# A hybrid SSD and gated-linear-attention layer with gated output projections

A Trainium2 kernel in Tile, and a series of changes to it. Each change is traced through the code, then its result is given.

The first phase walks blocks of 512 tokens in four chunks of 128. Projections and scans are generators, and `step` advances together all that were passed to `begin`, so their instructions interleave. Fp32 operands are split into F32R high and low parts, and `accum` spends three matmuls on each product into PSUM. The second phase runs gate, branch and output stages, each built from seven block products per pair with pre-added operands. Tile derives semaphores and slot releases from the recorded accesses, while `manual_schedule` keeps PE and SP in code order.

## The inputs

The reference program's inputs, by name, type and shape:

~~~text
x: float32 [1, 2048, 1024]
meta_tokens: float32 [16, 1024]
norm_w: float32 [1, 1024]
w_in: float32 [1, 1024, 8224]
conv_w: float32 [1, 4, 2048]
conv_b: float32 [1, 2048]
dt_bias: float32 [1, 16]
a_log: float32 [1, 16]
d_skip: float32 [1, 16]
ssd_norm_w: float32 [1, 1024]
gla_gate_w2: float32 [1, 16, 512]
gla_gate_b: float32 [1, 512]
gla_norm_w: float32 [1, 256]
w_branch: float32 [1, 2, 1024, 1024]
w_out: float32 [1, 1024, 1024]
final_norm_w: float32 [1024]
~~~

## The kernel

This version passes the check below. Parts that the changes do not touch are left out, as marked.

~~~python
from contextlib import ExitStack, nullcontext
import concourse.bass as bass
import concourse.tile as tile
from concourse import mybir
from concourse._compat import with_exitstack
F32 = mybir.dt.float32
F32R = mybir.dt.float32r
BF16 = mybir.dt.bfloat16
U8 = mybir.dt.uint8
AF = mybir.ActivationFunctionType
ALU = mybir.AluOpType
P = 128
D = 1024
KT = 8
META = 16
BLK = 512
NCH = BLK // P
SG = 4
GH = 4
NH = 16
EPS = 1e-6
NWR = 4
NSQ = 5
NT4 = 5
NACT = 8
NC1 = 6
SPINS = (28, 3, 5)
LEVELS = (64, 32, 16, 8, 4, 2)
NMSK = len(LEVELS) + 1
QSCALE = 128.0 ** -0.5
ITEMP = 1.0 / 16.0
T_SSD = 0
T_GLA = 16
T_GATE = 32
@with_exitstack
def trunk_kernel(ctx: ExitStack, tc: tile.TileContext, xm, xmt, w_feat, w_tok, w_zm, w_br, w_o,
# ... lines 37 to 41 left out
    def mk(pool, shape, dt, tag, **kw):
        cnt[0] += 1
        return pool.tile(shape, dt, tag=tag, name=f"{tag}_{cnt[0]}", **kw)
    base = ctx.enter_context(tc.tile_pool(name="base", bufs=1))
    wdram = ctx.enter_context(tc.tile_pool(name="wdram", bufs=1, space=bass.MemoryType.DRAM))
    dpool = ctx.enter_context(tc.tile_pool(name="dpool", bufs=2, space=bass.MemoryType.DRAM))
    mhalf = base.tile([P, 4], F32, name="mhalf")
    cst = base.tile([P, 4, P], F32, name="cst")
    hgw = base.tile([P, 2], F32, name="hgw")
    end_ot = base.tile([P, NCH, 256], F32, name="end_ot")
    end_gs = [base.tile([P, BLK], F32, name=f"end_g{j}") for j in range(2)]
    nc.vector.memset(mhalf, -0.5)
    def left(name):
        return wdram.tile([P, BLK], F32, tag=name, name=name, bufs=1)
    u_left = [[left(f"u_{b}_{kt}") for kt in range(KT)] for b in range(nblk)]
    y_left = [[[left(f"y{n}_{b}_{kt}") for kt in range(KT)] for b in range(nblk)] for n in range(2)]
    HB = BLK // 2
    UNIT = 2 * BLK
# ... lines 60 to 78 left out
    def late_store(dst, src, lag=1):
        stores.setdefault(step_no[0] + lag, []).append((dst, src))
    def new_sums(name):
        return [[wdram.tile([P, 2, BLK], F32, tag=f"{name}_t{i}_{j}", name=f"{name}_t{i}_{j}", bufs=1)
                 for j in range(4)] for i in range(2)]
    def braw_u(s):
        return lambda k, t: u_left[2 * s + t][k]
    def braw_y(n, s):
        return lambda k, t: y_left[n][2 * s + t][k]
    def braw_o(k, t):
        return w_o[t, :, k * BLK:(k + 1) * BLK]
# ... lines 90 to 102 left out
    outer = ctx.enter_context(tc.tile_pool(name="outer", bufs=1))
    first = ExitStack()
    early = first.enter_context(tc.tile_pool(name="early", bufs=2))
    upools = [outer, first.enter_context(tc.tile_pool(name="upool1", bufs=1))]
    wpool = first.enter_context(tc.tile_pool(name="wpool", bufs=3))
    bpool = first.enter_context(tc.tile_pool(name="bpool", bufs=1))
    wk = first.enter_context(tc.tile_pool(name="wk", bufs=2))
    sm = first.enter_context(tc.tile_pool(name="sm", bufs=4))
    const = first.enter_context(tc.tile_pool(name="const", bufs=1))
    pj = first.enter_context(tc.tile_pool(name="pj", bufs=3, space=bass.MemoryType.PSUM))
    pt = first.enter_context(tc.tile_pool(name="pt", bufs=3, space=bass.MemoryType.PSUM))
    pc = first.enter_context(tc.tile_pool(name="pc", bufs=2, space=bass.MemoryType.PSUM))
    def bank(pool, tag):
        return mk(pool, [P, 512], F32, tag)
# ... lines 117 to 119 left out
    pv = const.tile([P, 118], F32, name="pv")
# ... lines 121 to 127 left out
    ones_r = const.tile([P, P], F32R, name="ones_r")
# ... lines 129 to 133 left out
    def spin(n):
        for _ in range(n):
            nc.tensor.matmul(spin_bank[:, :P], ones_t, ones_t, start=True, stop=True)
    s_ssd = const.tile([P, SG, 256], F32, name="s_ssd")
    s_gla = const.tile([P, GH, 256], F32, name="s_gla")
    tails = const.tile([P, 16, 3], F32, name="tails")
# ... lines 140 to 142 left out
    def load_w(key, src, low=None):
# ... lines 144 to 150 left out
        else:
# ... lines 152 to 156 left out
            def low_part():
                (nc.gpsimd if low is None else nc.vector).tensor_tensor(hl[:, 1], raw, hl[:, 0].bitcast(F32),
                                                                        op=ALU.subtract)
                unsaved.append((kept[key], hl.bitcast(F32)))
            kept[key] = wdram.tile([P, 2, n], F32, tag="k_" + key, name="k_" + key, bufs=1)
# ... lines 162 to 166 left out
    def save(n):
        while len(unsaved) > n:
            nc.sync.dma_start(*unsaved.pop(0))
    def accum(ps, stat, mov, first, last, **kw):
        (sh, sl), (mh, ml) = stat, mov
        nc.tensor.matmul(ps, sh, mh, start=first, stop=False, **kw)
        nc.tensor.matmul(ps, sh, ml, start=False, stop=False, **kw)
        nc.tensor.matmul(ps, sl, mh, start=False, stop=last, **kw)
    def proj_feat(key, src, segs, moving, halves=range(2), pss=None):
        pss = pss or [bank(pj, "pj") for _ in segs]
        for half in halves:
            h, lo = load_w(f"{key}_{half}", src[:, half * 512:(half + 1) * 512])
            for k4 in range(4):
                kt = half * 4 + k4
                cs = slice(k4 * P, (k4 + 1) * P)
                for ps, (a, n) in zip(pss, segs):
                    accum(ps[:, :n], (h[:, cs], lo[:, cs]), moving(kt, a, n), kt == 0, kt == KT - 1)
        return pss
# ... lines 185 to 205 left out
    def halves_of(pool, tag):
        bks = [bank(pool, tag) for _ in range(2)]
        return bks, [(i // 2, bks[i // 2][:, i % 2 * 256:(i % 2 + 1) * 256]) for i in range(4)]
    def rstd_of(ssq, n, scale):
        r = mk(sm, [P, 4], F32, "rstd")
        nc.vector.tensor_scalar(r[:, :n], ssq, scale, EPS, op0=ALU.mult, op1=ALU.add)
        nc.gpsimd.tensor_tensor(r[:, :n], r[:, :n], mhalf[:, :n], op=ALU.pow)
        return r
    def split(h, lo, src):
        nc.scalar.activation(h, src, AF.Copy)
        nc.vector.tensor_tensor(lo, src, h.bitcast(F32), op=ALU.subtract)
    u_stores = []
    u_pools_taken = []
    def u_pair(tt):
        pair = mk(upools[len(u_pools_taken) % 2], [P, 2, KT * (META + BLK)], F32R, "u")[:, :, :KT * tt]
        u_pools_taken.append(tt)
        return [pair[:, i].rearrange("p (k t) -> p k t", k=KT) for i in range(2)]
    def scale_u(kt, xk, rbc):
        nc.vector.scalar_tensor_tensor(xk, xk, norm_w[:, kt:kt + 1], rbc, op0=ALU.mult, op1=ALU.mult)
    def to_u(b, kt, xk, uh, ul):
        m0 = 0 if b else META
        nc.scalar.activation(uh[:, kt, :m0 + BLK], xk, AF.Copy)
        if b:
            nc.scalar.dma_start(u_left[b][kt], xk[:, m0:])
        else:
            u_stores.append((u_left[b][kt], xk[:, m0:]))
        nc.vector.tensor_tensor(ul[:, kt, :m0 + BLK], xk, uh[:, kt, :m0 + BLK].bitcast(F32), op=ALU.subtract)
# ... lines 233 to 289 left out
        def fetch(src):
            xt = mk(early, [P, META + BLK], F32, "acc", bufs=4)[:, :BLK]
            nc.sync.dma_start(xt, src)
            return xt
        def fetch_rows(c):
            r0 = row0 + c * P
            return [fetch(xm[r0:r0 + P, i * BLK:(i + 1) * BLK]) for i in range(2)]
        def rows_rstd(xts, n):
            ss = mk(sm, [P, 1], F32, "ss")
            s2 = mk(sm, [P, 2], F32, "ss2")
            for i, xt in enumerate(xts):
                nc.scalar.activation(xt, xt, AF.Square, accum_out=s2[:, i:i + 1])
            nc.vector.tensor_tensor(ss, s2[:, 0:1], s2[:, 1:2], op=ALU.add)
            r = mk(sm, [P, 1], F32, "rs1")
            nc.vector.tensor_scalar(r[:n], ss[:n], 1.0 / D, EPS, op0=ALU.mult, op1=ALU.add)
            nc.gpsimd.tensor_tensor(r[:n], r[:n], mhalf[:n, 0:1], op=ALU.pow)
            return r
# ... lines 307 to 329 left out
    def fetch_u(b):
        next_u[b] = yield from load_u(b)
    with tc.manual_schedule(engines={mybir.EngineType.Activation, mybir.EngineType.DVE,
# ... lines 333 to 335 left out
        hv = const.tile([P, 2, NH], F32, name="hv")
        nc.sync.dma_start(hv, hvec)
        hcw = const.tile([P, 16, 4], F32, name="hcw")
        nc.vector.tensor_scalar(hcw, conv_w, 0.5, None, op0=ALU.mult)
        hcb = const.tile([P, 16], F32, name="hcb")
        nc.vector.tensor_scalar(hcb, conv_b, 0.5, None, op0=ALU.mult)
        hsw = const.tile([P, 8], F32, name="hsw")
        nc.vector.tensor_scalar(hsw, ssd_w, 0.5, None, op0=ALU.mult)
        nc.vector.tensor_scalar(hgw, gla_w, 0.5, None, op0=ALU.mult)
        nega = const.tile([P, NH], F32, name="nega")
# ... lines 346 to 350 left out
        w2 = const.tile([48, 512], F32R, name="w2")
        nc.scalar.activation(w2, w2r, AF.Copy)
        nc.vector.tensor_tensor(w2[32:48], w2r[32:48], w2[32:48].bitcast(F32), op=ALU.subtract)
        msk = const.tile([P, NMSK, P], U8, name="msk")
# ... lines 355 to 359 left out
    def new_block(b, u):
# ... lines 361 to 370 left out
        for nm in ("tkd", "tkc", "ntc", "wde", "ecu", "dec"):
            setattr(o, nm, mk(bpool, [P, 5, NH], F32, nm, bufs=1))
        o.cumd = mk(dpool, [NH, BLK], F32, "cumd")
        o.g_all = mk(bpool, [P, GH, META + BLK], F32, "g_all")
        o.both = None
        if o.m0:
            o.both = mk(early, [P, KT, 2 * META], F32R, "both", bufs=1)
            for i in range(2):
                nc.gpsimd.tensor_copy(o.both[:, :, i * META:(i + 1) * META], u[i][:, :, :META].bitcast(F32))
        o.alr = mk(bpool, [P, 5, 48], F32, "alr")
        o.mov = lambda kt, a, n: tuple(t[:, kt, a:a + n] for t in u)
        return o
    def dt_chain(o, psd):
        m0, nck, ci0 = o.m0, o.nck, o.ci0
        tkd, tkc, wde, ecu, dec = o.tkd, o.tkc, o.wde, o.ecu, o.dec
        def t80(tag):
            return mk(sm, [P, 5, NH], F32, tag, bufs=1)[:, :nck]
        x = t80("dx")
        for i in range(nck):
            nc.vector.tensor_tensor(x[:, i], psd[i][:, 256:272], hv[:, 0], op=ALU.add)
            nc.scalar.activation(
                o.alr[:, i].rearrange("p (r c) -> p r c", c=16),
                psd[i][:, 272:288].unsqueeze(1).to_broadcast([P, 3, 16]), AF.Copy)
        e = t80("de")
        nc.scalar.activation(e, x, AF.Abs)
        nc.scalar.activation(e, e, AF.Exp, scale=-1.0)
        w1 = t80("dw")
        nc.vector.tensor_scalar(w1, e, 1.0, None, op0=ALU.add)
# ... lines 399 to 403 left out
        nc.vector.scalar_tensor_tensor(dt, x, 0.0, ln, op0=ALU.max, op1=ALU.add)
        nc.vector.tensor_tensor(x, dt, nega.unsqueeze(1).to_broadcast([P, nck, NH]), op=ALU.mult)
        yield
        ps = bank(pt, "pt")
        nc.tensor.matmul(ps[:, :nck * NH], tri, x.rearrange("p c h -> p (c h)"), start=True, stop=True)
        nc.vector.tensor_copy(tkc[:, :nck].rearrange("p c h -> p (c h)"), ps[:, :nck * NH])
        nc.vector.tensor_scalar(o.ntc[:, :nck], tkc[:, :nck], -1.0, None, op0=ALU.mult)
        ps = bank(pt, "pt")
        if m0:
            nc.tensor.matmul(ps[:, :NH], ones[:META], x[:META, 0], start=True, stop=True)
        nc.tensor.matmul(ps[:, ci0 * NH:nck * NH], ones, x[:, ci0:].rearrange("p c h -> p (c h)"),
                         start=True, stop=True)
        psv = ps[:, :nck * NH].rearrange("p (c h) -> p c h", h=NH)
        nc.scalar.activation(dec[:, :nck], psv, AF.Exp)
        nc.vector.tensor_tensor(wde[:, :nck], psv, tkc[:, :nck], op=ALU.subtract)
        nc.vector.tensor_scalar(wde[:, :nck], wde[:, :nck], 0.0, None, op0=ALU.min)
        nc.scalar.activation(wde[:, :nck], wde[:, :nck], AF.Exp)
        nc.vector.tensor_tensor(wde[:, :nck], wde[:, :nck], dt, op=ALU.mult)
        nc.scalar.activation(ecu[:, :nck], tkc[:, :nck], AF.Exp)
        yield
        ps = bank(pt, "pt")
        for c in range(NCH):
            nc.tensor.transpose(ps[:NH, c * P:(c + 1) * P], tkc[:, ci0 + c], ident)
        cr = mk(early, [P, 3 + META + BLK], F32, "cin")[:NH, :BLK]
        nc.scalar.activation(cr, ps[:NH], AF.Copy)
        nc.scalar.dma_start(o.cumd, cr)
    def gates(o):
        m0, tt, chunks, g_all = o.m0, o.tt, o.chunks, o.g_all
        ast = mk(wk, [P, META + BLK], F32R, "act", bufs=NACT)[:48, :tt]
        for a, n in ([(0, META), (m0, BLK)] if m0 else [(0, BLK)]):
            ps = bank(pt, "pt")
            for i, (ca, cn) in enumerate(chunks):
                if a <= ca < a + n:
                    nc.tensor.transpose(ps[:48, ca - a:ca - a + cn], o.alr[:cn, i], ident[:cn, :cn])
            nc.scalar.activation(ast[:, a:a + n], ps[:48, :n], AF.Copy)
            nc.vector.tensor_tensor(ast[:32, a:a + n], ps[:32, :n], ast[:32, a:a + n].bitcast(F32),
                                    op=ALU.subtract)
            nc.scalar.activation(ast[:16, a:a + n], ps[:16, :n], AF.Copy)
        yield
        for h2 in range(0, GH, 2):
            gmt = mk(wk, [P, 2, META + BLK], F32, "tok4", bufs=NT4)
            for h in (h2, h2 + 1):
                gm = gmt[:, h % 2, :tt]
                gb = gate_b[:, h:h + 1]
                for i, (a, n) in enumerate(o.segs_all):
                    ps = bank(*((pt, "pt") if i else (pj, "pj")))
                    nc.tensor.matmul(ps[:, :n], w2[:, h * P:(h + 1) * P], ast[:, a:a + n],
                                     start=True, stop=True)
                    nc.vector.tensor_scalar(gm[:, a:a + n], ps[:, :n], gb, 0.0, op0=ALU.add, op1=ALU.min)
                    nc.scalar.activation(g_all[:, h, a:a + n], ps[:, :n], AF.Abs, bias=gb)
            ga = g_all[:, h2:h2 + 2, :tt]
            nc.scalar.activation(ga, ga, AF.Exp, scale=-1.0)
            nc.scalar.activation(ga, ga, AF.Ln, bias=1.0)
            yield
            for h in (h2, h2 + 1):
                nc.vector.tensor_tensor(gmt[:, h % 2, :tt], gmt[:, h % 2, :tt], g_all[:, h, :tt], op=ALU.subtract)
                for a, n in chunks:
                    nc.vector.tensor_tensor_scan(g_all[:, h, a:a + n], ones[:, :n], gmt[:, h % 2, a:a + n], 0.0,
                                                 op0=ALU.mult, op1=ALU.add)
                yield
    def ssd_proj(o, g):
        m0, tt = o.m0, o.tt
        feats = []
        zs = mk(wk, [P, NCH, 256], F32, "tok4", bufs=NT4)
# ... lines 468 to 476 left out
        for ps, dst in done:
            nc.scalar.activation(dst, ps, AF.Tanh, scale=0.5)
            nc.vector.scalar_tensor_tensor(dst, dst, 1.0, ps, op0=ALU.add, op1=ALU.mult)
        yield
# ... lines 481 to 501 left out
    def fetch_cb(o, g, c):
        cbs[g, c] = cb = mk(early, [P, 4, P], F32, "cb", bufs=3)
        nc.scalar.dma_start(cb, o.cumd[4 * g:4 * g + 4, c * P:(c + 1) * P].unsqueeze(0).to_broadcast([P, 4, P]))
# ... lines 505 to 512 left out
        def hb(t, n):
            return t.unsqueeze(2).to_broadcast([n, 4, 64])
# ... lines 515 to 523 left out
        def meta_state():
            ps = bank(pc, "pc")
            nc.tensor.matmul(ps[:, :256], btm[:META], xw[:META].rearrange("p a c -> p (a c)"),
                             start=True, stop=True)
            nc.vector.tensor_copy(s_ssd[:, g], ps[:, :256])
# ... lines 529 to 608 left out
    def gla_keys(o, h):
        t0 = T_GLA + 4 * h
        qs = mk(wk, [P, META + BLK], F32, "act", bufs=NACT)
        ps, = proj_feat(f"g{t0}", w_feat[t0], o.segs_real, o.mov)
        nc.scalar.activation(qs[:, :BLK], ps, AF.Copy, scale=QSCALE)
        yield
        kf = mk(wk, [P, META + BLK], F32, "act", bufs=NACT)
        for ps, (a, n) in zip(proj_feat(f"g{t0 + 1}", w_feat[t0 + 1], o.segs_all, o.mov), o.segs_all):
            nc.scalar.activation(kf[:, a:a + n], ps[:, :n], AF.Copy)
        return qs, kf
# ... lines 619 to 634 left out
    def gla_gates(o, h, gs):
        t0 = T_GLA + 4 * h
        end = o.b == nblk - 1 and h == GH - 1
        for j in range(2):
            pss = None
            for halves in ((0,), (1,)) if end and j else (range(2),):
                if pss:
                    yield
                pss = proj_feat(f"g{t0 + 2 + j}", w_feat[t0 + 2 + j], o.segs_real, o.mov, halves, pss)
            ps, = pss
            gg = end_gs[j] if end else mk(wk, [P, BLK], F32, "gg", bufs=4)
            nc.scalar.activation(gg, ps, AF.Tanh, scale=0.5)
            nc.vector.scalar_tensor_tensor(gg, gg, 1.0, ps, op0=ALU.add, op1=ALU.mult)
            gs.append(gg)
            yield
    def gla_proj(o, h):
# ... lines 651 to 653 left out
        if last and h == GH - 1:
# ... lines 655 to 657 left out
            yield
            yield from gla_gates(o, h - 1, held_gates.pop())
            yield from gla_gates(o, h, got["gs"])
        else:
            yield
            got["v"] = yield from gla_values(o, h)
            if last and h == GH - 2:
                begin(gla_scan(o, h, *keys, got))
                held_gates.append(got["gs"])
                yield
            else:
                yield
                yield from gla_gates(o, h, got["gs"])
                begin(gla_scan(o, h, *keys, got))
    held_gates = []
    def gla_scan(o, h, qs, kf, got):
        m0, tt = o.m0, o.tt
        gf = o.g_all[:, h, :tt]
        gr = gf[:, m0:]
        q = qs[:, :BLK]
        k = kf[:, m0:tt]
        grc = gr.rearrange("p (c t) -> p c t", t=P)
        kd = mk(wk, [P, META + BLK], F32, "act", bufs=NACT)
        gl = mk(sm, [P, NCH + 1], F32, "gl")
        nc.scalar.activation(gl[:, :NCH], grc[:, :, P - 1], AF.Copy, scale=ITEMP)
        if m0:
            nc.scalar.activation(gl[:, NCH:], gf[:, META - 1:META], AF.Copy, scale=ITEMP)
            nc.scalar.activation(kd[:, :META], gf[:, :META], AF.Exp, scale=-ITEMP, bias=gl[:, NCH:])
        for c in range(NCH):
            cs = slice(m0 + c * P, m0 + (c + 1) * P)
            nc.scalar.activation(kd[:, cs], gf[:, cs], AF.Exp, scale=-ITEMP, bias=gl[:, c:c + 1])
        nc.vector.tensor_tensor(kd[:, :tt], kd[:, :tt], kf[:, :tt], op=ALU.mult)
        egl = mk(sm, [P, NCH], F32, "egl")
        nc.scalar.activation(egl, gl[:, :NCH], AF.Exp)
        qg = mk(wk, [P, META + BLK], F32, "act", bufs=NACT)[:, :BLK]
        nc.scalar.activation(qg, gr, AF.Exp, scale=ITEMP)
        nc.vector.tensor_tensor(qg, qg, q, op=ALU.mult)
        xa = mk(wk, [P, 2, P], F32, "c1", bufs=NC1)
        kqs = {}
        def level_in(half):
            nb = BLK // (2 * half)
            npc = P // (2 * half)
            def view(t):
                return t.rearrange("p (b two h) -> p b two h", two=2, h=half)
            def view5(t):
                return t.rearrange("p (r o b two h) -> p r o b two h", o=2, b=npc, two=2, h=half)
            ex = mk(wk, [P, BLK], F32, "sq", bufs=NSQ)
            kq = mk(wk, [P, BLK], F32, "sq", bufs=NSQ)
            ev = view(ex)
            nc.vector.tensor_tensor(
                ex.rearrange("p (b s) -> p b s", s=2 * half), gr.rearrange("p (b s) -> p b s", s=2 * half),
                view(gr)[:, :, 0, half - 1:half].to_broadcast([P, nb, 2 * half]), op=ALU.subtract)
            nc.scalar.activation(ev[:, :, 0], ev[:, :, 0], AF.Exp, scale=-ITEMP)
            nc.scalar.activation(ev[:, :, 1], ev[:, :, 1], AF.Exp, scale=ITEMP)
            nc.vector.tensor_tensor(view(kq)[:, :, 0], ev[:, :, 0], view(k)[:, :, 0], op=ALU.mult)
            for i in range(2):
                nc.vector.tensor_tensor(view5(kq)[:, :, 1 - i, :, 1], view5(ex)[:, :, i, :, 1],
                                        view5(q)[:, :, i, :, 1], op=ALU.mult)
            kqs[half] = kq
        def level_out(half):
            kq = kqs.pop(half)
            ps = bank(pc, "pc")
            for r in range(2):
                nc.tensor.matmul(ps[:, r * P:(r + 1) * P], kq[:, 2 * r * P:(2 * r + 1) * P],
                                 kq[:, (2 * r + 1) * P:(2 * r + 2) * P], start=True, stop=True)
            pv2 = ps[:, :256].rearrange("p (r t) -> p r t", t=P)
            if half == 64:
                nc.scalar.activation(xa, pv2, AF.Copy)
            else:
                mi = msk[:, LEVELS.index(half)].unsqueeze(1).to_broadcast([P, 2, P])
                nc.vector.copy_predicated(xa, mi, pv2)
        level_in(64)
        yield
        if m0:
            ps = bank(pt, "pt")
            kdm = mk(wk, [P, P], F32, "bt")[:, :2 * META]
            nc.vector.tensor_copy(kdm.rearrange("p (r t) -> p r t", r=2),
                                  kd[:, :META].unsqueeze(1).to_broadcast([P, 2, META]))
            nc.tensor.transpose(ps[:2 * META, :P], kdm, ident)
            btm = mk(wk, [P, P], F32, "bt")
            nc.scalar.activation(btm[:2 * META], ps[:2 * META, :P], AF.Copy)
        ps = bank(pt, "pt")
        for c in range(NCH):
            nc.tensor.transpose(ps[:, c * P:(c + 1) * P], kd[:, m0 + c * P:m0 + (c + 1) * P], ident)
        kdt = [mk(wk, [P, NCH, P], F32R, "kdt", bufs=2) for _ in range(2)]
        split(*[t.rearrange("p c t -> p (c t)") for t in kdt], ps)
        level_in(32)
        level_out(64)
        level_in(16)
        yield
        if m0:
            ps = bank(pc, "pc")
            nc.tensor.matmul(ps[:, :256], btm[:2 * META], got["v"][1], start=True, stop=True)
            nc.vector.tensor_copy(s_gla[:, h], ps[:, :256])
        level_out(32)
        level_in(8)
        level_out(16)
# ... lines 755 to 759 left out
        def halves(t):
            return t.rearrange("p (r o b two) -> p r o b two", o=2, b=P // 2, two=2)
        pn = mk(wk, [P, 2, P // 2, 2], F32, "c1", bufs=NC1)
        for i in range(2):
            eo = pn[:, :, :, 1 - i]
            nc.vector.tensor_tensor(eo, halves(gr)[:, :, i, :, 1], halves(gr)[:, :, i, :, 0], op=ALU.subtract)
        nc.scalar.activation(pn, pn, AF.Exp, scale=ITEMP)
        for i in range(2):
            eo = pn[:, :, :, 1 - i]
            nc.vector.tensor_tensor(eo, eo, halves(q)[:, :, i, :, 1], op=ALU.mult)
            nc.vector.tensor_tensor(eo, eo, halves(k)[:, :, i, :, 0], op=ALU.mult)
        pd = mk(wk, [P, BLK], F32, "sq", bufs=NSQ)
        nc.vector.tensor_tensor(pd, q, k, op=ALU.mult)
        parts = []
        for src, n, tg, nb in ((pn.rearrange("p r b o -> p (r b o)"), 256, "c1", NC1), (pd, BLK, "sq", NSQ)):
            hl = [mk(wk, [P, n], F32R, tg, bufs=nb) for _ in range(2)]
            split(*hl, src)
            parts.append((hl, n))
        yield
        level_out(2)
        sums_ = []
        for hl, n in parts:
            ps = bank(pt, "pt")
            for i in range(2):
                nc.tensor.matmul(ps[:, :n], ones_r, hl[i], start=i == 0, stop=i == 1)
            sums_.append(ps)
        nc.vector.copy_predicated(xa, msk[:, len(LEVELS)].unsqueeze(1).to_broadcast([P, 2, P]),
                                  sums_[0][:, :256].rearrange("p (r t) -> p r t", t=P))
        att = mk(wk, [P, NCH, P], F32, "sq", bufs=NSQ)
        nc.vector.tensor_tensor(att.rearrange("p (r o) t -> p r o t", o=2),
                                xa.unsqueeze(2).to_broadcast([P, 2, 2, P]),
                                tris.unsqueeze(1).to_broadcast([P, 2, 2, P]), op=ALU.mult)
        nc.vector.copy_predicated(att, msk[:, 0].unsqueeze(1).to_broadcast([P, NCH, P]),
                                  sums_[1].rearrange("p (c t) -> p c t", t=P))
        atp = [mk(wk, [P, NCH, P], F32R, "atp", bufs=2) for _ in range(2)]
# ... lines 795 to 797 left out
        for r in range(2):
            nc.tensor.transpose(ps[:, r * P:(r + 1) * P], att[:, 2 * r + 1], ident)
        split(*[t[:, 1::2] for t in atp], ps[:, :256].rearrange("p (c t) -> p c t", t=P))
        yield
        very_last = o.b == nblk - 1 and h == GH - 1
        ot = end_ot if very_last else mk(wk, [P, NCH, 256], F32, "ot", bufs=1)
        ssq = mk(sm, [P, 4], F32, "ssq")
        def urgent():
            return tc.high_priority() if very_last else nullcontext()
        for c in range(NCH):
            more = c < NCH - 1 or o.b < nblk - 1
            po = bank(pc, "pc")
            vc = [t[:, c] for t in got["v"][0]]
            if more:
                accum(po[:, 256:], [t[:, c] for t in kdt], vc, True, True)
            accum(po[:, :256], [t[:, c] for t in atp], vc, True, False)
            nc.tensor.matmul(po[:, :256], qg[:, c * P:(c + 1) * P], s_gla[:, h], start=False, stop=True)
            with urgent():
                if more:
                    nc.vector.scalar_tensor_tensor(s_gla[:, h], s_gla[:, h], egl[:, c:c + 1], po[:, 256:],
                                                   op0=ALU.mult, op1=ALU.add)
                nc.scalar.activation(ot[:, c], po[:, :256], AF.Copy)
                jk = mk(wk, [P, 256], BF16, "junk", bufs=1)
                nc.scalar.activation(jk, po[:, :256], AF.Square, accum_out=ssq[:, c:c + 1])
            if c % 2:
                yield
        with urgent():
            r = rstd_of(ssq, 4, 1.0 / 256)
            for c in range(NCH):
                nc.scalar.activation(ot[:, c], ot[:, c], AF.Identity, scale=r[:, c:c + 1])
        if very_last:
            return
        yield
        gla_turn(ot, got["gs"], pt, "pt")
        yield
        for j in range(2):
            nc.scalar.dma_start(y_left[1][o.b][2 * h + j], got["gs"][j])
    def gla_turn(ot, gs, pool, tag):
        for j in range(2):
            ps = bank(pool, tag)
            for c in range(NCH):
                nc.tensor.transpose(ps[:, c * P:(c + 1) * P], ot[:, c, j * P:(j + 1) * P], ident)
            nc.vector.scalar_tensor_tensor(gs[j], ps, hgw[:, j:j + 1], gs[j], op0=ALU.mult, op1=ALU.mult)
    running, begun = [], []
    def begin(gen):
        begun.append(gen)
    def step():
        running.extend(begun)
        begun.clear()
        for gen in list(running):
            if next(gen, running) is running:
                running.remove(gen)
    def beside_unit(key):
        for j in range(4):
            for c in range(2):
                yield from make_sums(early, "wr", NWR, *sums[key], j, c, nc.sync)
    def w_gate(n, i, j):
        return w_feat[T_GATE + 2 * n + i, :, j * BLK:(j + 1) * BLK].rearrange("p (k c) -> p k c", c=P)
    area, ring = [], {"ar": (0, 8), "as": (8, 6), "br": (14, 2)}
    turn = dict.fromkeys(ring, 0)
    def part(tag):
        at0, n = ring[tag]
        i = at0 + turn[tag] % n
        turn[tag] += 1
        return area[0][:, i * BLK:(i + 1) * BLK]
    def raw_a(src):
        t = part("ar").rearrange("p (k c) -> p k c", c=P)
        nc.sync.dma_start(t, src)
        return t
    def sums_a(eng, a11, a12, a21, a22):
        s1, s2, s4 = [part("as").rearrange("p (k c) -> p k c", c=P) for _ in range(3)]
        eng.tensor_tensor(s1, a21, a22, op=ALU.add)
        eng.tensor_tensor(s2, s1, a11, op=ALU.subtract)
        eng.tensor_tensor(a21, a11, a21, op=ALU.subtract)
        eng.tensor_tensor(s4, a12, s2, op=ALU.subtract)
        return {1: a11, 2: a12, 3: s4, 4: a22, 5: s1, 6: s2, 7: a21}
    first_a = {}
    def begin_a():
        area.append(mk(outer, [P, 2, KT * (META + BLK)], F32, "u").rearrange("p i x -> p (i x)"))
        raws = {}
        for n in range(2):
            raws[n] = [raw_a(w_gate(n, i, j)) for i in range(2) for j in range(2)]
            yield
        for n in range(2):
            yield
            first_a[n] = sums_a(nc.gpsimd, *raws[n])
    ctx.enter_context(tc.manual_schedule(engines={mybir.EngineType.PE, mybir.EngineType.SP}))
    if True:
        for b in range(nblk):
            o = new_block(b, next_u[b])
# ... lines 888 to 903 left out
    def pool2(name, bufs, **kw):
        return second.enter_context(tc.tile_pool(name=name, bufs=bufs, reuse_waits="tile", **kw))
# ... lines 906 to 912 left out
    def raw_b():
        taken[0] += 1
        return part("br") if taken[0] % 7 > 4 else mk(npl, [P, BLK], F32, "br")
# ... lines 916 to 919 left out
    m_left = [[wdram.tile([P, 4, BLK], F32, tag=f"m_{b}_{j}", name=f"m_{b}_{j}", bufs=1) for j in range(2)]
              for b in range(nblk)]
    USES = {2: (0, 0), 5: (1, 1), 4: (1, 0), 3: (0, 1)}
    store = late_store
    added = {}
    def store_due(i):
        for k in sorted(k for k in stores if k <= i):
            for dst, src in stores.pop(k):
                nc.gpsimd.dma_start(dst, src)
        for k in sorted(k for k in added if k <= i):
            for dst, src in added.pop(k):
                nc.gpsimd.dma_start(dst, src, accum_op=ALU.add)
    class Stage:
        def __init__(self, name, key, npairs, araw, use, fetch=None, ahead=0, before=None):
            self.name, self.npairs, self.araw, self.use = name, npairs, araw, use
            self.fetch, self.ahead, self.before = fetch, ahead, before
            self.braw, self.sums = sums[key]
            self.b, self.braws, self.a, self.ps, self.snap = {}, {}, {}, {}, {}
        def load_b(self, p, j):
            src = {1: lambda j: self.braw(j, 0), 2: lambda j: self.braw(4 + j, 0), 3: lambda j: self.braw(4 + j, 1),
                   4: lambda j: self.sums[1][j][:, 1], 5: lambda j: self.sums[0][j][:, 1],
                   6: lambda j: self.sums[1][j][:, 0], 7: lambda j: self.sums[0][j][:, 0]}[p]
            raw = self.braws[p, j] = raw_b()
            nc.sync.dma_start(raw, src(j))
        def prep_b(self, p, j):
            raw = self.braws[p, j]
            t = mk(bp1 if p == 1 else bpl, [P, 2, BLK], F32R, f"b{p}")
            nc.scalar.activation(t[:, 0], raw, AF.Copy)
            nc.vector.tensor_tensor(t[:, 1], raw, t[:, 0].bitcast(F32), op=ALU.subtract)
            self.b[p, j] = t
        def load_a(self, n):
            def raw(i, j):
                return raw_a(self.araw(n, i, j))
            if n not in self.a:
                self.a[n] = raw(0, 0), raw(0, 1), raw(1, 0)
                return
            (a11, a12, a21), a22 = self.a[n], raw(1, 1)
            self.a[n] = sums_a(nc.vector, a11, a12, a21, a22)
        def prep_a(self, n, p):
            src = self.a[n][p]
            t = mk(apl, [P, 2, 4, P], F32R, "a")
            nc.scalar.activation(t[:, 0], src, AF.Copy)
            nc.vector.tensor_tensor(t[:, 1], src, t[:, 0].bitcast(F32), op=ALU.subtract)
            self.a[n][p] = t
        def product(self, n, p):
            key, pool = {1: ("a", pa), 6: ("a", pa), 5: ("a", pa), 3: ("a", pa), 2: ("c", pc2),
                         7: ("b", pb), 4: ("b", pb)}[p]
            if p in (1, 2, 7):
                self.ps[n, key] = bank(pool, "ps" + key)
            ps = self.ps[n, key]
            a = self.a[n][p]
            for j in range(4):
                bt = self.b[p, j]
                accum(ps, (a[:, 0, j], a[:, 1, j]), (bt[:, 0], bt[:, 1]), p in (1, 2, 7) and j == 0, j == 3,
                      skip_group_check=True)
            if p in (1, 6, 5):
                sn = mk(opl, [P, BLK], F32, "sn", bufs=6)
                nc.scalar.activation(sn, ps, AF.Copy)
                self.snap[n, p] = sn
            if p in USES:
                self.use(n, *USES[p], (self.snap[n, 5] if self.before else self.ps[n, "b"]) if p == 5 else ps,
                         self.snap.get((n, {2: 1, 5: 5, 4: 6}.get(p))))
    def io():
        return mk(opl, [P, BLK], F32, "io", bufs=8)
    def total(ps, snap):
        if snap is None:
            return ps
        nc.vector.tensor_tensor(snap, snap, ps, op=ALU.add)
        return snap
    def gate_stage(s):
        def use(n, i, t, ps, snap):
            x = total(ps, snap)
            th = io() if snap is None else snap
            nc.scalar.activation(th, x, AF.Tanh, scale=0.5)
            store(g_left[2 * s + t][2 * n + i], th)
        return Stage(f"gate{s}", ("g", s), 8,
                     w_gate, use)
    def branch_stage(s, nb):
        got = {}
        def fetch(n, i, t):
            d, b = 2 * n + i, 2 * s + t
            got[n, i, t] = io()
            nc.sync.dma_start(got[n, i, t], g_left[b][nb * 8 + d])
        def use(n, i, t, ps, snap):
            d, b = 2 * n + i, 2 * s + t
            th = got.pop((n, i, t))
            x = total(ps, snap)
            nc.vector.scalar_tensor_tensor(th, th, 1.0, x, op0=ALU.add, op1=ALU.mult)
            if nb == 0:
                store(m_left[b][d // 4][:, d % 4], th)
            else:
                added.setdefault(step_no[0] + 2, []).append((m_left[b][d // 4][:, d % 4], th))
        return Stage(f"br{nb}{s}", ("b", nb, s), 4,
                     lambda n, i, j: w_br[nb * 8 + 2 * n + i, :, j * BLK:(j + 1) * BLK].rearrange(
                         "p (k c) -> p k c", c=P), use, fetch, 3)
    def out_stage():
        fns, res, ssq, last = [], {}, {}, []
        rows = seq // P
        def fetch(n, i, t):
            r0 = (2 * n + i) * P
            res[n, i, t] = r = io()
            nc.sync.dma_start(r, xm[META + r0:META + r0 + P, t * BLK:(t + 1) * BLK])
        def before(n, i, t, snap):
            r = res[n, i, t]
            if snap is not None:
                nc.vector.scalar_tensor_tensor(r, snap, 0.5, r, op0=ALU.mult, op1=ALU.add)
        def use(n, i, t, ps, snap):
            row = 2 * n + i
            with tc.high_priority() if row == rows - 1 else nullcontext():
                finish(row, n, i, t, ps)
        def finish(row, n, i, t, ps):
            r = res[n, i, t]
            nc.vector.scalar_tensor_tensor(r, ps, 0.5, r, op0=ALU.mult, op1=ALU.add)
            first = (n, i) not in ssq
            if first:
                ssq[n, i] = mk(spl, [P, 2], F32, "ssf")
            q = ssq[n, i]
            jk = area[0][:, 16 * BLK:].bitcast(BF16)
            nc.scalar.activation(jk, r, AF.Square, scale=D ** -0.5, accum_out=q[:, t:t + 1])
            while last:
                last.pop()()
            ends = row >= rows - 1 or row == rows - 3
            if first:
# ... lines 1043 to 1045 left out
            while len(fns) < 2:
                fns.append(mk(npl, [P, BLK], F32, "br"))
                nc.sync.dma_start(fns[-1], fnw[:, (len(fns) - 1) * BLK:len(fns) * BLK].to_broadcast([P, BLK]))
            nc.vector.tensor_scalar(q[:, 0:1], q[:, 0:1], q[:, 1:2], EPS, op0=ALU.add, op1=ALU.add)
            nc.gpsimd.tensor_tensor(q[:, 0:1], q[:, 0:1], mhalf[:, 0:1], op=ALU.pow)
            def scale_act(o, dst):
                nc.scalar.activation(o, o, AF.Identity, scale=q[:, 0:1])
                nc.scalar.dma_start(dst, o)
            for hf in (t, 1 - t):
# ... lines 1055 to 1068 left out
                else:
                    last.append(lambda o=o, dst=dst: scale_act(o, dst))
        return Stage("out", ("o",), seq // (2 * P),
                     lambda n, i, j: m_left[(2 * n + i) // 4][j][:, :, (2 * n + i) % 4 * P:((2 * n + i) % 4 + 1) * P],
                     use, fetch, 3, before)
    stages = []
    for s in range(nsb):
        stages += [gate_stage(s), branch_stage(s, 0), branch_stage(s, 1)]
    stages.append(out_stage())
    PS = (1, 2, 6, 7, 5, 3, 4)
    order, begins = [], []
    for st in stages:
        begins.append(len(order))
        for n in range(0, st.npairs, 2):
            order += [(st, n + i, p) for p in PS for i in range(2)]
    AHEAD, LOAD = 5, 7.5
    todo = {}
    def at(pos, fn):
        pos = max(pos, -1)
        todo.setdefault(int(pos // 1), []).append((pos, len(todo), fn))
    for j in range(4):
        at(-1, lambda j=j: stages[0].load_b(1, j))
    for i, (st, n, p) in enumerate(order):
        if st is stages[0] and n < 2:
            st.a[n] = first_a[n]
        elif p == 1:
            at(i - LOAD + (n % 2), lambda st=st, n=n: st.load_a(n))
            at(i - LOAD + 1.5, lambda st=st, n=n: st.load_a(n))
    for si, st in enumerate(stages):
        for q in range(28):
            p, j = PS[q // 4], q % 4
            pos = begins[si] - 12 + 0.8 * q if si else -0.99 + 0.2 * (q // 4) if q < 16 else 2 * (q // 4 - 4)
            if si or p > 1:
                at(pos - (4.8 if si else 0.1), lambda st=st, p=p, j=j: st.load_b(p, j))
            at(pos, lambda st=st, p=p, j=j: st.prep_b(p, j))
    for i, (st, n, p) in enumerate(order):
        if p in USES and st.fetch:
            at(i - st.ahead - (2 if st.before and p == 4 else 0), lambda st=st, n=n, p=p: st.fetch(n, *USES[p]))
        if p in USES and st.before:
            at(i - 1, lambda st=st, n=n, p=p: st.before(n, *USES[p], st.ps[n, "b"] if p == 5 else
                                                        st.snap.get((n, {2: 1, 4: 6}.get(p)))))
    for i, (st, n, p) in enumerate(order):
        at(i - AHEAD if i >= AHEAD else -0.95 + 0.1 * i, lambda st=st, n=n, p=p: st.prep_a(n, p))
    begun_at = [begins[3 * s] for s in range(nsb)]
    spots = [g + 9 + 5 * k for g in begun_at for k in range(8)]
    late_sums = [make_sums(opl, "io", 8, *sums[key], j, c, None) for key in late for j in range(4) for c in range(2)]
    for pos, gen in zip(spots, late_sums):
        for k in range(2):
            at(pos + 2 * k, lambda gen=gen: next(gen, None))
    def run(i):
        for _, _, fn in sorted(todo.get(i, []), key=lambda e: e[0]):
            fn()
    if True:
        run(-1)
        for i, (st, n, p) in enumerate(order):
            step_no[0] = i
            st.product(n, p)
            if i == 5:
                gla_turn(end_ot, end_gs, pb, "psb")
                for j in range(2):
                    nc.gpsimd.dma_start(y_left[1][nblk - 1][2 * (GH - 1) + j], end_gs[j])
            store_due(i)
            run(i)
        store_due(len(order) + 9)
def _layout(inputs):
    import numpy as np
    x = np.asarray(inputs["x"])[0]
    xm = np.concatenate([np.asarray(inputs["meta_tokens"]), x], axis=0)
    w_in = np.asarray(inputs["w_in"])[0]
    f = w_in.dtype
    def tiles(w, width):
        n = w.shape[1] // width
        t = w.reshape(KT, P, n, width).transpose(2, 1, 0, 3)
        return np.ascontiguousarray(t.reshape(n, P, KT * width))
    o_z, o_xs, o_b, o_c, o_dt = 0, 1024, 2048, 2560, 3072
    o_q, o_k, o_v, o_g, o_a, o_m = 3088, 3600, 4112, 5136, 6160, 6176
    def cols(o, n):
        return w_in[:, o:o + n]
# ... lines 1147 to 1152 left out
    w_zm = tiles(np.concatenate([cols(o_z, 256), cols(o_dt, 16), cols(o_a, 16)], axis=1), 288)[0]
    w_feat = tiles(np.concatenate(feat, axis=1), P)
    w_tok = tiles(np.concatenate([cols(o_z, 1024), cols(o_v, 1024)], axis=1), 256)
    wb = np.asarray(inputs["w_branch"])[0]
# ... lines 1157 to 1170 left out
    def pcol(v):
        return v.reshape(-1, P).T
# ... lines 1173 to 1189 left out
def kernel(**inputs):
# ... lines 1191 to 1195 left out
    for name, a in _layout(inputs).items():
        a = _np.ascontiguousarray(a)
        arrays[f"in_{name}"] = a
        args.append(nc.dram_tensor(f"in_{name}", a.shape, mybir.dt.from_np(a.dtype), kind="ExternalInput").ap())
    shape = inputs["x"].shape
    args.append(nc.dram_tensor("out_h", shape[1:], F32, kind="ExternalOutput").ap())
# ... lines 1202 to 1206 left out
~~~

## The check

Each version is built for the chip and then run in the instruction-level simulator with its race detector on. The run must end, and the outputs must be finite and agree with the reference within bounds. A version can fail by a data race (a PSUM bank conflict among them), a semaphore race, a deadlock, NaN or inf, wrong values, a read of memory that it has not written, or a refusal by the build. The simulator fills memory that was never written with NaN and refuses most reads of bytes that still belong to an earlier tile. Tile gives a tile its slot at its first write; tiles of one tag take their slots in the order in which the code first writes them, while other ready work may be reordered; a deadlock over slots is found when the kernel is built.

## Change 1, to the kernel above

This one passes the check and is taken as given; a later change starts from it.

~~~diff
--- before.py
+++ after.py
@@ -424,7 +424,7 @@
         ps = bank(pt, "pt")
         for c in range(NCH):
             nc.tensor.transpose(ps[:NH, c * P:(c + 1) * P], tkc[:, ci0 + c], ident)
-        cr = mk(early, [P, 3 + META + BLK], F32, "cin")[:NH, :BLK]
+        cr = mk(wk, [P, BLK], F32, "sq", bufs=NSQ)[:NH]
         nc.scalar.activation(cr, ps[:NH], AF.Copy)
         nc.scalar.dma_start(o.cumd, cr)
     def gates(o):
@@ -682,11 +682,14 @@
         nc.scalar.activation(gl[:, :NCH], grc[:, :, P - 1], AF.Copy, scale=ITEMP)
         if m0:
             nc.scalar.activation(gl[:, NCH:], gf[:, META - 1:META], AF.Copy, scale=ITEMP)
-            nc.scalar.activation(kd[:, :META], gf[:, :META], AF.Exp, scale=-ITEMP, bias=gl[:, NCH:])
+            kdm = mk(sm, [P, 2, META], F32, "kdm", bufs=1)
+            nc.scalar.activation(kdm, gf[:, :META].unsqueeze(1).to_broadcast([P, 2, META]), AF.Exp,
+                                 scale=-ITEMP, bias=gl[:, NCH:])
+            nc.vector.tensor_tensor(kdm, kdm, kf[:, :META].unsqueeze(1).to_broadcast([P, 2, META]), op=ALU.mult)
         for c in range(NCH):
             cs = slice(m0 + c * P, m0 + (c + 1) * P)
             nc.scalar.activation(kd[:, cs], gf[:, cs], AF.Exp, scale=-ITEMP, bias=gl[:, c:c + 1])
-        nc.vector.tensor_tensor(kd[:, :tt], kd[:, :tt], kf[:, :tt], op=ALU.mult)
+        nc.vector.tensor_tensor(kd[:, m0:tt], kd[:, m0:tt], k, op=ALU.mult)
         egl = mk(sm, [P, NCH], F32, "egl")
         nc.scalar.activation(egl, gl[:, :NCH], AF.Exp)
         qg = mk(wk, [P, META + BLK], F32, "act", bufs=NACT)[:, :BLK]
@@ -730,10 +733,7 @@
         yield
         if m0:
             ps = bank(pt, "pt")
-            kdm = mk(wk, [P, P], F32, "bt")[:, :2 * META]
-            nc.vector.tensor_copy(kdm.rearrange("p (r t) -> p r t", r=2),
-                                  kd[:, :META].unsqueeze(1).to_broadcast([P, 2, META]))
-            nc.tensor.transpose(ps[:2 * META, :P], kdm, ident)
+            nc.tensor.transpose(ps[:2 * META, :P], kdm.rearrange("p r t -> p (r t)"), ident)
             btm = mk(wk, [P, P], F32, "bt")
             nc.scalar.activation(btm[:2 * META], ps[:2 * META, :P], AF.Copy)
         ps = bank(pt, "pt")
~~~

## Change 2, to the kernel above

~~~diff
--- before.py
+++ after.py
@@ -1118,12 +1118,12 @@
     def run(i):
         for _, _, fn in sorted(todo.get(i, []), key=lambda e: e[0]):
             fn()
-    if True:
+    with tc.manual_schedule(engines={mybir.EngineType.PE, mybir.EngineType.SP}):
         run(-1)
         for i, (st, n, p) in enumerate(order):
             step_no[0] = i
             st.product(n, p)
-            if i == 5:
+            if i == 1:
                 gla_turn(end_ot, end_gs, pb, "psb")
                 for j in range(2):
                     nc.gpsimd.dma_start(y_left[1][nblk - 1][2 * (GH - 1) + j], end_gs[j])
~~~

The change opens a `manual_schedule` for PE and SP around the final loop and calls `gla_turn` on `end_ot` after product 1 instead of product 5. Two things are to be checked: whether that schedule may open inside the one already entered through `ctx`, and whether the transposes placed earlier in PE order wait only on `end_ot` writes and `psb` banks that can complete without later PE work.

The outer `manual_schedule`, entered on `ctx`, names PE and SP and stays open until the function returns. The inner `with` names the same two engines and closes first. Both ask for code order on PE and SP, so the inner block adds no engine and no ordering that the loop does not already have.

`PS` starts 1, 2, 6, 7 and each entry serves two `n`, so steps 0 to 5 use only the keys "a" and "c". Product 7 asks for the first `psb` bank at step 6, so at step 1 no product holds one. `gla_turn` fills a bank with four transposes and its `scalar_tensor_tensor` on DVE frees it.

`end_ot` comes from `po` matmuls and the scaling by `r`, and `end_gs` from the gate projections. Both come from first-phase generators, which the final loop never advances, so their matmuls precede the transposes on PE. The stores to `y_left` move earlier, still ahead of the late sums, whose positions start at 9. Every wait is on earlier work.

Verdict: it passes the check.

Result: the version passed the check.

## Change 3, to the kernel above

~~~diff
--- before.py
+++ after.py
@@ -821,17 +821,20 @@
                 nc.scalar.activation(jk, po[:, :256], AF.Square, accum_out=ssq[:, c:c + 1])
             if c % 2:
                 yield
-        with urgent():
-            r = rstd_of(ssq, 4, 1.0 / 256)
+        r = rstd_of(ssq, 4, 1.0 / 256)
+        def scaled():
             for c in range(NCH):
                 nc.scalar.activation(ot[:, c], ot[:, c], AF.Identity, scale=r[:, c:c + 1])
         if very_last:
+            end_scale.append(scaled)
             return
+        scaled()
         yield
         gla_turn(ot, got["gs"], pt, "pt")
         yield
         for j in range(2):
             nc.scalar.dma_start(y_left[1][o.b][2 * h + j], got["gs"][j])
+    end_scale = []
     def gla_turn(ot, gs, pool, tag):
         for j in range(2):
             ps = bank(pool, tag)
@@ -1123,6 +1126,8 @@
         for i, (st, n, p) in enumerate(order):
             step_no[0] = i
             st.product(n, p)
+            if i == 2:
+                end_scale.pop()()
             if i == 5:
                 gla_turn(end_ot, end_gs, pb, "psb")
                 for j in range(2):
~~~

The change puts the final scaling of `ot` into a function `scaled`, which the very last head defers through `end_scale` to step 2 of the final loop, and drops `urgent` around it. Two things are to be checked: whether the `sm` slot holding `r` still belongs to `r` when `scaled` reads it, and whether `end_ot` is scaled before `gla_turn` transposes it.

`r` is a `rstd` tile of `sm`, a tag with four slots. Tile makes one release per tile, dependent on all its accessors, and schedules only when the context exits, so the four activations recorded at step 2 count as accessors. A later owner of the slot waits for that release, and `pool2` opens the second-phase pools with `reuse_waits="tile"`. The wait cannot close a circle: the activations read only `r` and `end_ot`, which come from `po` and `ssq`, and no product of the final loop feeds them. ACT is outside the final schedule's PE and SP.

`very_last` holds for one pair, `o.b == nblk - 1` and `h == GH - 1`, so one function is appended and `end_scale.pop()()` takes it at `i == 2`. `gla_turn(end_ot, ...)` follows at `i == 5`, and its transposes read the `ot[:, c]` that the activations rewrote, a read after write that Tile orders. Every other head calls `scaled()` before its own `gla_turn`. `urgent` only set priority, so the arithmetic is unchanged.

Verdict: it passes the check.

Result: the version passed the check.

## Change 4, on top of change 1

~~~diff
--- before.py
+++ after.py
@@ -689,7 +689,7 @@
         for c in range(NCH):
             cs = slice(m0 + c * P, m0 + (c + 1) * P)
             nc.scalar.activation(kd[:, cs], gf[:, cs], AF.Exp, scale=-ITEMP, bias=gl[:, c:c + 1])
-        nc.vector.tensor_tensor(kd[:, m0:tt], kd[:, m0:tt], k, op=ALU.mult)
+        nc.vector.tensor_tensor(kd[:, :tt], kd[:, :tt], kf[:, :tt], op=ALU.mult)
         egl = mk(sm, [P, NCH], F32, "egl")
         nc.scalar.activation(egl, gl[:, :NCH], AF.Exp)
         qg = mk(wk, [P, META + BLK], F32, "act", bufs=NACT)[:, :BLK]
~~~

The change widens the multiplication of `kd` by `kf` in `gla_scan` from the columns `m0:tt` back to `:tt`. Two things are to be checked: whether `kd[:, :META]` has been written before this instruction reads it in a block with `m0` set, and whether the meta state still takes its keys from `kdm` alone.

In the version it starts from, the writes to `kd` before this multiplication are the four activations on `kd[:, cs]`, with `cs = slice(m0 + c * P, m0 + (c + 1) * P)`. With `m0` equal to `META = 16` they cover columns 16 to 527. The exponential of the meta columns goes to `kdm`. The widened `tensor_tensor` reads `kd[:, :tt]`, columns 0 to 527, so its first 16 columns are read before anything has written them in this tile.

`kd` is an `act` tile, and that tag has `NACT = 8` slots. `qs` and `kf` of heads 0 to 2 and `kd` and `qg` of heads 0 and 1 are already ten such tiles ahead of head 2's `kd`, so a slot arrives carrying an earlier `act` tile's bytes. The simulator refuses that read.

The meta state takes its keys from `kdm` alone, and the transposes of `kd` start at `m0`. On a chip the stray products would land in columns that nothing printed reads; only the simulator's rule is broken.

Verdict: it reads memory that it has not written, or goes out of bounds.

Result: the version read memory that it had not written, or went out of bounds.

~~~text
RuntimeError: Attempt to read data for sbuf tensor act_531_3574 (id: 417) accessed memory that's potentially conflicting with
  - act_293_2244 (line 44, id: 238)
~~~

## Change 5, on top of change 3

~~~diff
--- before.py
+++ after.py
@@ -1121,14 +1121,12 @@
     def run(i):
         for _, _, fn in sorted(todo.get(i, []), key=lambda e: e[0]):
             fn()
-    if True:
+    with tc.manual_schedule(engines={mybir.EngineType.PE, mybir.EngineType.SP}):
         run(-1)
         for i, (st, n, p) in enumerate(order):
             step_no[0] = i
             st.product(n, p)
-            if i == 2:
-                end_scale.pop()()
-            if i == 5:
+            if i == 1:
                 gla_turn(end_ot, end_gs, pb, "psb")
                 for j in range(2):
                     nc.gpsimd.dma_start(y_left[1][nblk - 1][2 * (GH - 1) + j], end_gs[j])
~~~

The change opens a `manual_schedule` for PE and SP around the final loop, removes the `end_scale.pop()()` call at step 2, and calls `gla_turn` after product 1 instead of product 5. Two things are to be checked: whether `end_ot` has been multiplied by `r` when `gla_turn` transposes it, and whether the schedule may open inside the one already entered through `ctx`.

In the version it starts from, the last head of the last block does not scale its output inside `gla_scan`. It computes `r = rstd_of(ssq, 4, 1.0 / 256)`, runs `end_scale.append(scaled)` and returns. The four `AF.Identity` activations with `scale=r[:, c:c + 1]` exist only in the body of `scaled`, and for this head the one call was `end_scale.pop()()` at step 2. The diff deletes that call, so the list keeps its entry and the activations are never issued.

At step 1 `gla_turn` therefore transposes `end_ot` as copied from `po`, without the division by the root mean square. It multiplies by `hgw` and `end_gs` and stores the result to `y_left[1][nblk - 1]`, entries 6 and 7. The second branch stage consumes these, so the last 512 tokens get one head at the wrong scale, per token. Moving the call from step 5 to step 1 plays no part in this.

The inner `manual_schedule` names PE and SP, the engines of the one open on `ctx`; it adds no instruction that could scale the tile. The output values are wrong.

Verdict: it gives wrong values.

Result: the version gave wrong values.

~~~text
output 0 (1, 2048, 1024): relative error 5.474e-01 (under 2e-2 is asked for); farthest at (0, 1915, 997): -75.00581359863281 for 52.88779067993164
~~~
